# A change to a kernel

A Trainium2 kernel in raw Bass. Each change is traced through the code before it is run; then its result is given, and at the end why.

## The inputs

From the reference program:

~~~python
D_MODEL = 1024
BATCH = 1
SEQ = 256
DEPTH = 2
HEAD_DIM = 64
BLOCK = 128
LRU_WIDTH = D_MODEL // 2
LRU_BLOCKS = 8
LRU_BLOCK = LRU_WIDTH // LRU_BLOCKS
CONV_WIDTH = 4
LRU_C = 8.0
FOX_HEADS = (D_MODEL // 2) // HEAD_DIM
DIL_HEADS = (D_MODEL // 2) // HEAD_DIM
DIL_PATTERN = ((128, 1), (512, 4), (2048, 16))
SWA_Q_HEADS = (D_MODEL // 2) // HEAD_DIM
SWA_KV_HEADS = 2
SWA_WINDOW = 128
MEM_LEN = 256
XA_HEADS = 4
XA_HEAD_DIM = D_MODEL // XA_HEADS
D_FF = 4 * D_MODEL
ROPE_THETA = 10000.0
EPS = 1e-6
N_EVEN = (DEPTH + 1) // 2
N_ODD = DEPTH // 2
FOX_W = FOX_HEADS * HEAD_DIM
DIL_W = DIL_HEADS * HEAD_DIM
SWA_QW = SWA_Q_HEADS * HEAD_DIM
SWA_KW = SWA_KV_HEADS * HEAD_DIM
AB_IN = 2 * LRU_WIDTH + 3 * FOX_W + FOX_HEADS
AB_MIX = LRU_WIDTH + FOX_W
CD_IN = 3 * DIL_W + SWA_QW + 2 * SWA_KW
CD_MIX = DIL_W + SWA_QW
DEPTH_2 = 1
GRID_W = 64
N_Q_HEADS = 8
N_KV_HEADS = 2
ATTN_WIDTH = N_Q_HEADS * HEAD_DIM
KV_WIDTH = N_KV_HEADS * HEAD_DIM
Q_BLOCK = 128
DN_HEADS = 8
def setup_inputs(seed=0):
    out = dict(first_inputs(seed))
    for name, value in second_inputs(seed + 1).items():
        if name != "x":
            out[name + "_2"] = value
    return out
def setup_inputs(seed=0):
    import zlib
    import numpy as np
    out = dict(_drawn_inputs(seed))
    spreads = {}
    factors = {'lru_b_a': 8.0,
     'lru_b_i': 3.425,
     'cd_sink': 8.0,
     'xa_norm': 3.073,
     'b_ada_2': 5.005,
     'norm1_w_2': 3.358,
     'q_norm_w_2': 8.0,
     'k_norm_w_2': 8.0,
     'dn_norm_w_2': 7.719,
     'norm2_w_2': 3.332}
    for name, (base, spread) in spreads.items():
        noise = np.random.default_rng([zlib.crc32(name.encode()), seed]).standard_normal(out[name].shape)
        drawn = base * np.exp(spread * noise) if base else spread * noise
        out[name] = __import__('jax').numpy.asarray(drawn.astype(out[name].dtype))
    for name, factor in factors.items():
        out[name] = (out[name] * factor).astype(out[name].dtype)
    return out
~~~

## The kernel

This version passes the check below. Parts that the changes do not touch are left out, as marked.

~~~python
import itertools
import math
from contextlib import ExitStack
import numpy as np
import concourse.bass as bass
from concourse import mybir
F32 = mybir.dt.float32
ALU = mybir.AluOpType
ACT = mybir.ActivationFunctionType
AX = mybir.AxisListType
P = 128
S = 256
D = 1024
DC = D // P
TT = S // P
FF = 4096
FC = FF // P
HD = 64
# ... lines 19 to 24 left out
SLOTS = 6
UNIT = DC * 512
# ... lines 27 to 47 left out
        at, n = CONS[name]
# ... lines 49 to 105 left out
    for layer in range(2):
# ... lines 107 to 135 left out
def program(nc, a, out, plan):
    ctx = ExitStack()
    with ctx:
        def sb(name, n):
            return ctx.enter_context(nc.sbuf_tensor(name, [P, n], F32))
        def sem(name):
            return ctx.enter_context(nc.semaphore(name))
        ring = sb("ring", SLOTS * UNIT)
        xTt, hTt, side = sb("xT", DC * S), sb("hT", DC * S), sb("side", 2080)
        cols, cons, small_w = sb("cols", NCOL), sb("cons", NCON), sb("small_w", 64 + 256 + 128)
        arena, lru_w_, rtp = sb("arena", 13104), sb("lru_w", 1024), sb("root_pairs", 1024)
        more, rt, rs, sml = sb("more", 1280), sb("root", S), sb("rstd", S), sb("sml", 856)
        extra = sb("extra", UNIT)
        pb = ctx.enter_context(nc.psum_tensor("pb", [P, 8, 512], F32))
        def view(t, at, *shape):
            v = t[:, at:at + math.prod(shape)]
            if len(shape) == 2:
                return v.rearrange("p (a b) -> p a b", a=shape[0])
            if len(shape) == 3:
                return v.rearrange("p (a b c) -> p a b c", a=shape[0], b=shape[1])
            return v
        def col(name, i=0, n=1):
            at = COLS[name][0] + i
            return cols[:, at:at + n]
# ... lines 160 to 166 left out
        xT, hT, memT = view(xTt, 0, DC, S), view(hTt, 0, DC, S), view(side, 0, DC, S)
        qT, kT, vt, yT = (view(arena, 2048 * i, *((2, 1024) if i == 2 else (DC, S))) for i in range(4))
# ... lines 169 to 180 left out
        zk, rk = view(extra, 0, 2, S), view(extra, 512, 2, S)
        hid, hrelu = view(arena, 0, FC, S), view(more, 0, 2, 512)
# ... lines 183 to 185 left out
        uz = [more[:, S * i:S * (i + 1)] for i in range(4)]
        wsum = [view(arena, 10240, 4, S), view(arena, 11264, 4, S), view(arena, 12288, 3, S)]
        hsum = [view(hTt, 512 * i, 4, P) for i in range(4)]
        vw = [view(arena, 6144, 4, S), view(arena, 7168, 4, S), view(arena, 10240, 4, S)]
        mw = [view(arena, 10752, 4, S), view(arena, 11776, 4, S), view(lru_w_, 0, 4, S)]
# ... lines 191 to 196 stand in the diff
        cth, dzt = view(arena, 5120, 4, S), view(more, 0, 4, S)
        gq, gk, gv = view(side, 0, 4, S), view(arena, 3072, 2, S), view(arena, 3584, 2, P)
        ra2 = view(arena, 4096, 2, S)
        swapped2 = [view(arena, at, 2, S) for at in (4608, 9232, 9744)]
# ... lines 201 to 209 left out
        d_vf, d_vs, d_v2 = view(more, 0, 2, 8, HD), view(arena, 7168, 2, 8, HD), view(arena, 8192, 2, 8, HD)
# ... lines 211 to 237 left out
        GATES_AT = plan[2]
# ... lines 239 to 242 left out
        slot_of = [u % SLOTS for u in range(GATES_AT)] + [R0, R1, R0, R1, R0, R1, LSLOT, R0]
# ... lines 244 to 272 left out
        for e in range(NE):
            for j in range(NU):
                i = NU * e + j
                units.append((a["w_experts"][i], D, 512))
                slot_of.append(SLOTS + 3 if i == ONCE else SLOTS + 5 if i == TWICE else ESLOT[(i - (i > ONCE) - (i > TWICE)) % len(ESLOT)])
        nth = [slot_of[:u + 1].count(slot_of[u]) for u in range(len(units))]
        sga, sgd = view(ring, GSLOT * UNIT, DC, S), view(ring, GSLOT * UNIT + DC * S, DC, S)
        loaded = [sem(f"slot_loaded{i}") for i in range(SLOTS + 6)]
        halves_in, sums_begun = sem("halves_loaded"), sem("sums_begun")
        first_half_read, refill_half_in = sem("first_expert_half_read"), sem("refill_half_loaded")
        filled = [sem(f"bank_filled{i}") for i in range(8)]
        freed = [sem(f"bank_freed{i}") for i in range(8)]
        small_w_in, filler_ready = sem("small_weights_loaded"), sem("filler_rows")
        small_in, late_in, lru_w_in = sem("small_loaded"), sem("constants_loaded"), sem("lru_w_loaded")
        x_in, mem_in, out_sent = sem("x_loaded"), sem("mem_loaded"), sem("out_sent")
        hs_ready, raw_x_ready = sem("h_scaled"), sem("first_raw_rows")
        first_part = [sem(f"first_unit_part{i}_loaded") for i in range(3)]
        zq_ready, swapped = sem("queries_scaled"), sem("halves_swapped")
        mw_ready, mh_ready = sem("mixer_weights_summed"), sem("mixer_rows_summed")
# ... lines 292 to 297 stand in the diff
        sum_ready, raw_ready, raw_act = sem("squares_summed"), sem("raw_rows"), sem("raw_rows_scalar")
        mn_ready = sem("mem_normed")
        pads, uc_ready, gin_ready, gth_ready = sem("pads_zeroed"), sem("u_convolved"), sem("gelu_inner"), sem("gelu_tanh")
        hb_ready, ly_ready, la_ready = sem("half_biases"), sem("lru_exponent"), sem("lru_decay")
        lw_ready, lx_ready, lru_out = sem("lru_ratio"), sem("lru_root"), sem("lru_out")
# ... lines 303 to 325 left out
        dve_step, act_step = sem("dve_step"), sem("act_step")
# ... lines 327 to 334 left out
        marks = [0] * 8
# ... lines 336 to 338 left out
        HEADS = dict(STAGES)
        FIRST_HEAD = {}
        for _s, _h in STAGES:
            FIRST_HEAD[_s] = sum(HEADS[s] for s in FIRST_HEAD)
        CAUSAL = {"fox": "m_fox", "dil": "m_dil", "swa": "m_swa"}
        FOX = [("fox", p) for p in range(4)]
        CD = [(stage, p) for stage in ("dil", "swa") for p in range(4)]
        WIDE = ("xa0", "xa1")
        FINISHED = (0, 1, 2, 3, 6, 7, 4, 5)
        HALF = (slice(0, 4), slice(4, 8))
# ... lines 349 to 354 stand in the diff
        FIVE, THREE = ("k", "v0", "v1", "q0", "q1"), ("k", "q0", "q1")
        SUMS_OF_UP = {1: ("s1", "s3", "s2", "s4")}
        def sum_count(layer, i, which):
            return 4 * (7 * layer + i - 1) + SUMS_OF_UP.get(i, ("s1", "s2", "s3", "s4")).index(which) + 1
        def weight_sums(layer, which, n):
# ... lines 360 to 362 left out
        def block_of(layer, which):
            rows_ = kT if which == "k" else qT
            at_ = 4 * (which != "q0")
            return [rows_[:, at_ + 2 * f:at_ + 2 * f + 2, TOK[t]] for t in range(TT) for f in range(2)]
        ROTATED = [qT[:, 0:2, :], qT[:, 2:4, :], kT[:, 0:2, :], kT[:, 2:4, :], qT[:, 4:6, :], qT[:, 6:8, :], kT[:, 4:6, :]]
        def mixer_block(which):
            at_ = 4 if which == "kc" else 8
# ... lines 370 to 377 left out
        def raw(k):
            return (lru_w_, rtp)[k // 4][:, S * (k % 4):S * (k % 4) + S]
# ... lines 380 to 389 left out
        def copied(eng, *names):
            for name in names:
                b, _, use = fillings[name]
                eng.wait_ge(freed[b], use)
# ... lines 394 to 398 left out
        def first(item):
# ... lines 400 to 403 left out
        def _(pe):
            at, bank, hs = [0], [0], [0]
            def fill(name, b=None):
                if b is None:
                    b = bank[0]
                    bank[0] = (b + 1) % 4
                if taken[b]:
                    pe.wait_ge(freed[b], taken[b])
                taken[b] += 1
                fillings[name] = (b, None, taken[b])
                return pb[:, b, :]
            def mark(ins, name, complete=True, u=None):
                b, _, use = fillings[name]
                marks[b] += 1
                ins.then_inc(filled[b], 1)
                if complete:
                    fillings[name] = (b, marks[b], use)
                if u is not None:
                    unit_read[u] = (b, marks[b])
            def take():
                while at[0] in ada_units:
                    at[0] += 1
                u = at[0]
                at[0] += 1
                if u in (NDENSE + ESLOT.index(R0), NDENSE + ESLOT.index(GSLOT)):
                    pe.wait_ge(halves_in, 32)
                if u == NDENSE + TWICE + 1:
                    pe.wait_ge(refill_half_in, 16)
                if u < len(units) - 1:
                    pe.wait_ge(loaded[slot_of[u]], {SLOTS + 2: 32, SLOTS + 3: 48, SLOTS + 5: 96}.get(slot_of[u], 16) * nth[u])
                return slot_ap(u), u
# ... lines 435 to 454 left out
            def raw_columns(tag, norm_tag):
                n = FOLDED.index(norm_tag)
                def ready(i):
                    if norm_tag == "cd":
                        pe.wait_ge(raw_act, 4 + i + 1)
                    elif i % 2 == 0:
                        pe.wait_ge(raw_ready, 2 * n + i // 2 + 1)
# ... lines 462 to 504 left out
            def open_projection(tag):
                proj["w"] = [take(), take()]
                proj["tag"] = tag
                proj["banks"] = [fill(f"{tag}{b // 2}_{b % 2}", b) for b in range(4)]
            def project(k, half_=None, first=False, final=False):
                for c in range(DC) if half_ is None else range(4 * half_, 4 * half_ + 4):
                    w, u = proj["w"][c // 4]
                    last = nc.tensor.matmul(proj["banks"][c // 2][:, (c % 2) * S:(c % 2 + 1) * S],
                                            w[:, k, (c % 4) * P:(c % 4 + 1) * P], yT[:, k, :],
                                            start=first and c % 2 == 0, stop=final, skip_group_check=True)
                    if final and c % 2:
                        mark(last, f"{proj['tag']}{c // 4}_{c % 4 // 2}", u=u if c % 4 == 3 else None)
            def between_fox(h, part):
# ... lines 518 to 523 left out
                elif h < 6:
                    copied(pe, f"o{2 * (h - 4)}")
                    project(h, part)
                elif h + part == 7:
                    copied(pe, "o4")
                    project(6, h - 6)
            def lead_fox():
                open_projection("abo")
                pe.wait_ge(lru_out, 1)
                project(0, 0, first=True)
            def between_cd(g, part):
                if g == 1 and part == 1:
                    open_projection("cdo")
                if g >= 2 and (g + part) % 2 == 1:
# ... lines 538 to 548 stand in the diff
                    if p == 0:
                        ready[stage]()
                    ps = [fill(f"s{first(item) + e}", 4 + e) for e in range(2)]
                    last = [None, None]
                    for qb in range(2):
                        nk = P if qb == 0 else S
                        for e in range(2):
                            q = qT[half(e), p if stage != "swa" else 4 + p, qb * P:(qb + 1) * P]
                            k = kT[half(e), p if stage != "swa" else 4 + p // 2, 0:nk]
                            last[e] = mm(ps[e][:, qb * S:qb * S + nk], q, k, True, stage != "fox")
                        if stage == "fox":
                            for e in range(2):
                                at_ = HD * e + 2 * p + e
                                pick = ident[half(e), at_:at_ + 1].broadcast_to([HD, P])
# ... lines 563 to 574 left out
                def weigh(item):
                    stage, p = item
# ... lines 577 to 580 left out
                    at_ = [512 + HD * (p // 2) if stage == "swa" else HD * (2 * p + e) for e in range(2)]
# ... lines 582 to 610 left out
            def attention(stage, ready, between=None):
                h0, heads = FIRST_HEAD[stage], HEADS[stage]
                def values(h, kb):
                    return [vt[:, kb, 256 * h + P * j:256 * h + P * (j + 1)] for j in range(2)]
                def turn(h):
                    n = h0 + h
                    pe.wait_ge(pn_ready, n + 1)
                    ps = fill(f"t{n}", 6)
                    for kb in range(2):
                        for qb in range(2):
                            c = kb * S + qb * P
                            last = nc.tensor.transpose(ps[:, c:c + P], pr[:, n % 2, qb, kb * P:(kb + 1) * P], ident)
                    mark(last, f"t{n}")
                def weigh(h):
                    n = h0 + h
                    copied(pe, f"t{n}")
                    ps = fill(f"o{n}", 7)
                    for j in range(2):
                        o = ps[:, j * S:(j + 1) * S]
                        mm(o, values(h, 0)[j], pT[:, n % 2, 0:S], True, False)
                        last = mm(o, values(h, 1)[j], pT[:, n % 2, S:2 * S], False, True)
                    mark(last, f"o{n}")
                for h in range(heads):
                    if between is not None:
                        between(h, 0)
                    turn(h)
                    if h == 0:
                        ready()
                    if h + 2 < heads:
                        head_scores(stage, h + 2)
                    if between is not None:
                        between(h, 1)
                    weigh(h)
# ... lines 644 to 723 left out
            def down(e):
                copied(pe, f"ht{e}")
                ps = fill(f"dn{e}", 3)
                for m in range(2):
                    w, u = take()
                    for i in range(4):
                        f = 4 * m + i
                        if u == NDENSE + ONCE:
                            part = (w[0], w[1][:, 0:1024], w[1][:, 1024:2048], w[2])[i].rearrange("p (q n) -> p q n", q=4)
                        elif u != NDENSE + TWICE:
                            part = w[i // 2].rearrange("p (f q n) -> p f q n", f=2, q=4)[:, i % 2]
# ... lines 735 to 755 left out
            def down_by_features(e):
                copied(pe, f"ht{e}")
                for c in range(2):
                    w, u = take()
                    ps = fill(f"last{c}", 3 if c == 0 else 0)
                    for f in range(8):
                        if c == 1 and f % 2 == 0:
                            pe.wait_ge(last_part[f // 2], 16)
                        part = w[f // 4].rearrange("p (f q n) -> p f q n", f=4, q=4)[:, f % 4]
# ... lines 765 to 771 left out
            def begin_sums(quarters):
                for q in quarters:
                    for c in range(2):
                        last = nc.tensor.matmul(pb[:, 4 + q, c * S:(c + 1) * S], ident, xT[:, 4 * c + q, :], start=c == 0, stop=False,
                                                skip_group_check=True)
# ... lines 777 to 784 left out
            def first_unit():
# ... lines 786 to 789 left out
                for k in range(DC):
                    if k % 2 == 0:
                        if k < 6:
                            pe.wait_ge(first_part[k // 2], 16)
                        else:
                            pe.wait_ge(loaded[slot_of[u]], 16)
# ... lines 796 to 836 left out
            def cross_columns(layer, which, banks, middle=None):
                w, u = take()
                cross_unit[layer, which] = u
                m = [view(t, 0, 4, S) for t in (lru_w_, rtp)] if which == "k" else [hT[:, HALF[b_], :] for b_ in range(2)]
                n = 3 * layer + THREE.index(which)
                ps = {}
                place = {"1": (0, 0), "2": (0, 0), "4": (0, 1), "5": (1, 0), "3": (1, 0), "6": (2, 0), "7": (2, 1)}
                lhs = {"1": w[:, HALF[0], FEAT[0]], "5": vw[0], "6": vw[1], "7": w[:, HALF[0], FEAT[1]], "4": vw[2],
                       "2": w[:, HALF[1], FEAT[0]], "3": w[:, HALF[1], FEAT[1]]}
                rhs = {"1": m[0][:, :, TOK[0]], "5": vh[0], "6": vh[1], "7": vh[2], "4": m[1][:, :, TOK[1]],
                       "2": m[1][:, :, TOK[0]], "3": vh[3]}
                for x in "1567423":
                    b, side_ = place[x]
                    name = f"x{which}{layer}_{b}"
                    if x in "156":
                        ps[b] = fill(name, banks[b])
                    if x in "5674":
                        pe.wait_ge(vw_ready, weight_sums(layer, which, "5674".index(x) + 1))
                    if which != "q1" and x in "5673":
                        pe.wait_ge(vh_ready, 8 * layer + 4 * (which == "q0") + "5673".index(x) + 1)
                    if x == "4":
                        pe.wait_ge(q1_copied, n + 1)
                    if x == "3":
                        pe.wait_ge(out_ready, blocks_out_of(layer, which, 1))
                    for f in range(2):
                        for k in range(4):
                            if which == "q0" and x == "1" and f == 0:
                                pe.wait_ge(h_ready, (8, 32)[layer] + k + 1)
                            o = side_ * S + f * P
                            last = nc.tensor.matmul(ps[b][:, o:o + P], lhs[x][:, k, f * P:(f + 1) * P], rhs[x][:, k, :],
                                                    start=x in "156" and f == 0 and k == 0, stop=x not in "15" and k == 3,
                                                    skip_group_check=True)
                    mark(last, name, True, u if x == "3" else None)
                    product_done["cross", layer, which, x] = (banks[b], marks[banks[b]])
                    if x == "6" and middle is not None:
                        middle()
            def cross(layer):
                columns(f"xk{layer}_0_", raw, ready=lambda k: pe.wait_ge(mn_ready, 9 * layer + k + 1), banks=(5, 6))
                norm_of_sum(f"xa{layer}")
                cross_columns(layer, "k", (4, 7, 5))
                for i in range(2):
# ... lines 878 to 886 left out
                    for n, (j, l, r, sums, weights) in enumerate((((0, 0), "11", "11", 0, 0), ((3, 1), "12", "21", 0, 0),
# ... lines 888 to 896 left out
                        for k in range(4):
                            last = nc.tensor.matmul(pv[j[0]][:, FEAT[j[1]]], rows_[l](k), cols_[r](k),
                                                    start=k == 0 and n < 4, stop=k == 3, skip_group_check=True)
                        mark(last, f"pv{layer}_{i}_{j[0]}", True, u if n == 6 else None)
                        product_done["value", layer, i, n] = (pv_bank := fillings[f"pv{layer}_{i}_{j[0]}"][0], marks[pv_bank])
                hs[0] += 8
                cross_columns(layer, "q0", (0, 1, 2))
                stage = f"xa{layer}"
                def first_scores():
# ... lines 906 to 921 stand in the diff
                n = 7 * layer + i - 1
                banks = (4, 6, 5) if i % 2 == 0 else (0, 2, 1)
                ps = {}
                place = {"1": (0, 0), "2": (0, 0), "4": (0, 1), "5": (1, 0), "3": (1, 0), "6": (2, 0), "7": (2, 1)}
                lhs = {"1": w[:, HALF[0], FEAT[0]], "5": us1, "6": us2, "7": w[:, HALF[0], FEAT[1]], "4": w[:, HALF[1], FEAT[1]],
                       "2": w[:, HALF[1], FEAT[0]], "3": us4}
                rhs = {"1": hT[:, HALF[0], TOK[0]], "5": ut[0], "6": ut[1], "7": ut[2], "4": ut[3],
                       "2": hT[:, HALF[1], TOK[0]], "3": hT[:, HALF[1], TOK[1]]}
                for x in "1567423":
                    b, side_ = place[x]
# ... lines 932 to 942 left out
                    for f in range(2):
                        for k in range(4):
# ... lines 945 to 947 left out
                            last = nc.tensor.matmul(ps[b][:, o:o + P], lhs[x][:, k, f * P:(f + 1) * P], rhs[x][:, k, :],
                                                    start=x in "156" and f == 0 and k == 0, stop=x not in "15" and k == 3,
                                                    skip_group_check=True)
                    mark(last, name, True, u if x == "3" else None)
                    product_done["up", layer, i, x] = (banks[b], marks[banks[b]])
            def mlp(layer):
# ... lines 954 to 959 left out
                for i in range(8):
                    side_, g = divmod(i, 4)
# ... lines 962 to 973 left out
                    for n in order:
# ... lines 975 to 981 left out
                        for k in range(4):
                            last = nc.tensor.matmul(pq[j[0]][:, FEAT[j[1]]], rows_[l](k), cols_[r](k),
                                                    start=g == 0 and k == 0 and n < 4, stop=g == 3 and k == 3,
                                                    skip_group_check=True)
# ... lines 986 to 998 left out
            def mixer_columns(which, banks, middle=None):
# ... lines 1000 to 1003 left out
                place = {"1": (0, 0), "2": (0, 0), "4": (0, 1), "5": (1, 0), "3": (1, 0), "6": (2, 0), "7": (2, 1)}
                lhs = {"1": w[:, HALF[0], FEAT[0]], "5": mw[0], "6": mw[1], "7": w[:, HALF[0], FEAT[1]], "4": mw[2],
# ... lines 1006 to 1008 left out
                for x in "1567423":
                    b, side_ = place[x]
# ... lines 1011 to 1021 left out
                    for f in range(2):
                        for k in range(4):
# ... lines 1024 to 1026 left out
                            last = nc.tensor.matmul(ps[b][:, o:o + P], lhs[x][:, k, f * P:(f + 1) * P], rhs[x][:, k, :],
                                                    start=x in "156" and f == 0 and k == 0, stop=x not in "15" and k == 3,
                                                    skip_group_check=True)
# ... lines 1030 to 1108 left out
            def quarter(tag, w, c, u=None):
# ... lines 1110 to 1127 left out
            for d in range(2):
                for t in range(TT):
                    for e in range(2):
                        at_ = (2 * d + t) * P
# ... lines 1132 to 1462 left out
        def _(sp):
# ... lines 1464 to 1494 left out
            for u in order:
# ... lines 1496 to 1565 left out
                if u == 0:
                    for i in range(4):
                        part = slice(i * UNIT // 4, (i + 1) * UNIT // 4)
# ... lines 1569 to 1571 left out
                else:
                    for i in range(4):
                        part = slice(i * UNIT // 4, (i + 1) * UNIT // 4)
                        sp.dma_start(t[:, at:at + UNIT][:, part], w[:, part]).then_inc(last_part[i], 16)
# ... lines 1576 to 1590 left out
        def _(pool):
            b, done = product_done["mixer", "qd", "3"]
            pool.wait_ge(filled[b], done)
            pool.wait_ge(mn_ready, 9)
            for c in range(DC):
                nc.gpsimd.tensor_scalar(raw(c), memT[:, c, :], col("mem_norm1", c), None, ALU.mult).then_inc(mn_ready, 1)
# ... lines 1597 to 1601 left out
            pool.wait_ge(filled[b], m)
# ... lines 1603 to 1631 left out
        def _(act):
            def fn(o, i, f, **kw):
                return nc.scalar.activation(o, i, f, **kw)
            steps = [0]
            def link(ins):
                steps[0] += 1
                ins.then_inc(act_step, 1)
                act.wait_ge(act_step, steps[0])
            def copy(name, dst, src=lambda ps: ps, scale=1.0):
                ps, free = full(act, name)
                fn(dst, src(ps), ACT.Copy, scale=scale).then_inc(free, 1)
# ... lines 1643 to 1649 left out
            def pair_squares(tag, gain=None):
                for i in range(4):
                    copied(act, f"{tag}{i // 2}_{i % 2}")
                    if gain is not None:
                        fn(raw(2 * i + 1), xT[:, 2 * i + 1, :], ACT.Copy, scale=gain(2 * i + 1)).then_inc(raw_act, 1)
                    fn(sq[:, 2 * i:2 * i + 2, :], xT[:, 2 * i:2 * i + 2, :], ACT.Square).then_inc(norm_sq, 2)
# ... lines 1656 to 1673 left out
            def paired(items, out_of, more_=None, first_=None):
                def exps(item):
                    stage, p = item
                    for e in range(2):
# ... lines 1678 to 1682 left out
                        if stage == "swa":
                            ins = fn(es[:, e, :], nmx[:, e, :], ACT.Exp, bias=col("sink", 2 * p + e))
                        ins.then_inc(p_ready, 1)
                def turned(item):
                    for e in range(2):
                        copy(f"t{first(item) + e}", pT[:, e, 0:384], lambda ps: ps[:, 0:384])
# ... lines 1689 to 1691 left out
                for i, item in enumerate(items):
                    turned(item)
                    if i + 1 < len(items):
                        exps(items[i + 1])
                    copy(f"early{first(item)}", out_of(i)[:, 0:P], lambda ps: ps[:, 384:512])
# ... lines 1697 to 1703 stand in the diff
                    e = n % 2
                    act.wait_ge(mx_ready, n + 1)
                    ps, free = full(act, f"s{n}")
                    for qb in range(2):
                        ins = fn(pr[:, e, qb, :], pairs(ps)[:, qb, :], ACT.Exp, bias=nmx[:, e, qb:qb + 1],
                                 accum_out=den[:, e, qb:qb + 1])
                    ins.then_inc(free, 1)
                exps(0)
                exps(1)
                last_copy()
                for h in range(heads):
# ... lines 1715 to 1720 stand in the diff
                def exps(p):
                    for e in range(2):
                        n = h0 + 2 * p + e
                        probs, bias, total = grouped(p, e)
# ... lines 1725 to 1748 left out
            fn(csil, col("c", 0, 8), ACT.Tanh, scale=0.5).then_inc(c_tanh, 1)
# ... lines 1750 to 1780 left out
            def first_block(layer, which):
                b, m = product_done["cross", layer, which, "1"]
                act.wait_ge(filled[b], m)
                fn(block_of(layer, which)[1], pairs(pb[:, b, :])[:, 0, :].rearrange("p (f t) -> p f t", f=2), ACT.Copy).then_inc(q1_copied, 1)
            def last_block(layer, which):
                b, _, use = fillings[f"x{which}{layer}_0"]
                act.wait_ge(out_ready, blocks_out_of(layer, which, 2))
                fn(block_of(layer, which)[0], pairs(pb[:, b, :])[:, 0, :].rearrange("p (f t) -> p f t", f=2), ACT.Copy).then_inc(freed[b], 1)
            def cross(layer, added):
# ... lines 1790 to 1794 left out
                root(f"xa{layer}")
                first_block(layer, "k")
                last_block(layer, "k")
                for i in range(2):
                    b, m = product_done["value", layer, i, 0]
                    act.wait_ge(filled[b], m)
                    fn(vt[:, 0, 512 * i:512 * i + S], pb[:, b, 0:S], ACT.Copy).then_inc(vp_ready, 1)
# ... lines 1802 to 1808 stand in the diff
                def product(x):
                    b, m = product_done["up", layer, i, x]
                    act.wait_ge(filled[b], m)
                def relu(z, src, j=None):
                    ins = fn(z, src, ACT.Relu)
                    if j is None:
                        link(ins)
                    else:
                        b, _, use = fills[j]
                        ins.then_inc(freed[b], 1)
                        act.wait_ge(freed[b], use)
                def square(z, f, t):
                    fn(hid[:, 4 * i + 2 * f:4 * i + 2 * f + 2, TOK[t]], pairs(z), ACT.Square).then_inc(hid_ready, 1)
                product("1")
                act.wait_ge(hid_ready, hid_count(layer, i - 1))
                fn(uz[0], pb[:, fills[0][0], FEAT[0]], ACT.Copy).then_inc(p1_copied, 1)
# ... lines 1825 to 1835 left out
            def mlp(layer):
# ... lines 1837 to 1843 left out
                for i in range(2):
# ... lines 1845 to 1847 left out
                    act.wait_ge(filled[b], m)
                    ps = pb[:, b, :]
                    fn(quarters[0], ps[:, FEAT[0]], ACT.Copy).then_inc(q_copied, 1)
                    for c in FINISHED[4 * i:4 * i + 4]:
                        copied(act, f"dn{layer}_{c // 4}_{c % 4}")
                        if layer == 0:
                            fn(raw(c), xT[:, c, :], ACT.Copy, scale=col("cd_norm", c)).then_inc(raw_act, 1)
                            fn(sq[:, c, :], xT[:, c, :], ACT.Square).then_inc(norm_sq, 1)
                        else:
                            fn(sq[:, c, :], xT[:, c, :], ACT.Square)
                            fn(raw(c), xT[:, c, :], ACT.Square, scale=col("final_norm", c)).then_inc(norm_sq, 2)
# ... lines 1859 to 1861 left out
            def first_of_mixer(which, scale):
                b, m = product_done["mixer", which, "1"]
                act.wait_ge(filled[b], m)
                fn(mixer_block(which)[1], pb[:, b, FEAT[0]].rearrange("p (f t) -> p f t", f=2), ACT.Copy, scale=scale).then_inc(m1_copied, 1)
            def last_of_mixer(which, scale):
                b, _, use = fillings[f"cd_{which}0"]
                act.wait_ge(mout_ready, 2 * (MIXER.index(which) // 2) + 2)
                fn(mixer_block(which)[0], pb[:, b, FEAT[0]].rearrange("p (f t) -> p f t", f=2), ACT.Copy, scale=scale).then_inc(freed[b], 1)
            def swap_halves(r):
                for p in range(0, P, 32):
                    other = p + 32 if p % 64 == 0 else p - 32
                    z = zr[other:other + 32, 2 * r:2 * r + 2, :] if r < 6 else zk[other:other + 32]
                    fn(ROTATED[r][p:p + 32], z, ACT.Copy).then_inc(swapped, 1)
# ... lines 1875 to 1883 left out
            act.wait_ge(filled[b], m)
            fn(vt[:, 0, FEAT[0]], pb[:, b, FEAT[0]], ACT.Copy).then_inc(mv_copied, 1)
# ... lines 1886 to 1904 left out
            fn(raw(1), ps[:, 0:S], ACT.Sqrt, scale=1.0 / D, bias=eps).then_inc(free, 1)
# ... lines 1906 to 1928 left out
            fn(alog, col("a_log", 0, NE), ACT.Exp).then_inc(sp_exp, 1)
# ... lines 1930 to 2054 left out
        def _(dve):
            V = nc.vector
            steps = [0]
            def link(ins):
                steps[0] += 1
                ins.then_inc(dve_step, 1)
                dve.wait_ge(dve_step, steps[0])
# ... lines 2062 to 2076 left out
            def add(tag, gain=None):
                for i in range(4):
                    name = f"{tag}{i // 2}_{i % 2}"
                    ps, free = full(dve, name)
                    V.tensor_tensor(xT[:, 2 * i:2 * i + 2, :], xT[:, 2 * i:2 * i + 2, :], pairs(ps), ALU.add).then_inc(free, 1)
                    if gain is not None:
                        copied(dve, name)
                        V.tensor_scalar(raw(2 * i), xT[:, 2 * i, :], gain(2 * i), None, ALU.mult).then_inc(raw_ready, 1)
# ... lines 2085 to 2102 left out
            def paired(items, more_=None, behind=None):
                for i, item in enumerate(items):
                    stage, p = item
# ... lines 2106 to 2149 left out
            def attention(stage, between=None):
                h0, heads = FIRST_HEAD[stage], HEADS[stage]
                def row_max(h):
                    n = h0 + h
                    ps, free = full(dve, f"s{n}")
                    V.tensor_reduce(nmx[:, n % 2, :], pairs(ps), AX.X, ALU.max, negate=True).then_inc(mx_ready, 1)
                def scale(h):
                    n = h0 + h
                    e = n % 2
                    copied(dve, f"s{n}")
                    link(V.reciprocal(den[:, e, :], den[:, e, :]))
                    for qb in range(2):
                        ins = V.tensor_scalar(pr[:, e, qb, :], pr[:, e, qb, :], den[:, e, qb:qb + 1], None, ALU.mult)
                    ins.then_inc(pn_ready, 1)
                row_max(0)
                for h in range(heads):
                    if h + 1 < heads:
                        row_max(h + 1)
                    scale(h)
                    if between is not None:
                        between(h)
# ... lines 2171 to 2174 left out
            for c in range(DC):
                V.tensor_scalar(raw_x[:, c, :], xT[:, c, :], col("ab_norm", c), None, ALU.mult).then_inc(raw_x_ready, 1)
# ... lines 2177 to 2183 left out
            V.tensor_scalar(hbi, col("b_i", 0, 4), 0.5, None, ALU.mult).then_inc(hb_ready, 1)
# ... lines 2185 to 2196 left out
            V.tensor_scalar(fz[3], ps[0:8, 0:S], col("fox_b")[0:8, :], -1.0, ALU.add, ALU.mult).then_inc(free, 1)
# ... lines 2198 to 2231 left out
            for c in range(4):
                ins = V.tensor_tensor_scan(l_i[:, c, :], l_a[:, c, :], uc[:, c, :], 0.0, ALU.mult, ALU.add)
                link(ins)
                V.scalar_tensor_tensor(yT[:, c, :], l_i[:, c, :], 0.5, gt[:, c, :], ALU.mult, ALU.mult).then_inc(lru_out, 1)
# ... lines 2236 to 2242 left out
            for c in range(DC):
                V.scalar_tensor_tensor(raw(c), memT[:, c, :], col("mem_norm0", c), rs[:, :], ALU.mult, ALU.mult).then_inc(mn_ready, 1)
            add("abo")
            def cross(layer):
# ... lines 2247 to 2276 left out
                weight_sum(layer, "q1", 1)
                weight_sum(layer, "q1", 2)
                block_22(layer, "q0")
                weight_sum(layer, "q1", 3)
# ... lines 2281 to 2293 stand in the diff
                else:
                    b, done = product_done["cross", layer, which, x]
                dve.wait_ge(filled[b], done)
                return b
            def weight_sum(layer, which, n):
# ... lines 2299 to 2301 left out
                w11, w12, w21, w22 = (w[:, HALF[a_], FEAT[b_]] for a_ in range(2) for b_ in range(2))
                if n == 1:
                    dve.wait_ge(loaded[slot_of[u]], 16 * nth[u])
# ... lines 2305 to 2335 left out
            def product_of(b, side_):
                return pb[:, b, FEAT[side_]].rearrange("p (f t) -> p f t", f=2)
            def block_22(layer, which):
# ... lines 2339 to 2342 left out
                V.tensor_tensor(c21, c12, product_of(b, 1), ALU.add).then_inc(freed[b], 1)
                copied(dve, f"x{which}{layer}_2")
                b = after_product(layer, which, "5")
                V.tensor_tensor(c22, c21, product_of(b, 0), ALU.add).then_inc(out_ready, 1)
            def block_21(layer, which):
# ... lines 2348 to 2351 left out
                V.tensor_tensor(c21, c21, product_of(b, 1), ALU.subtract).then_inc(out_ready, 1)
            def block_12(layer, which):
                b = after_product(layer, which, "3")
                c12 = block_of(layer, which)[1]
                V.tensor_tensor(c12, c12, product_of(b, 0), ALU.add).then_inc(freed[b], 1)
            def collect_values(layer, i):
# ... lines 2358 to 2361 left out
                for n in (4, 5, 6):
                    b, done = product_done["value", layer, i, n]
                    dve.wait_ge(filled[b], done)
# ... lines 2365 to 2368 left out
                V.tensor_tensor(c21, c22, p[1][:, FEAT[0]], ALU.subtract).then_inc(v_ready, 1)
# ... lines 2370 to 2372 left out
                for j, b in enumerate(banks):
                    V.memset(spare[:, j:j + 1], 0.0).then_inc(freed[b], 1)
            def weigh_modulation(i, f):
                u = [v for v in ada_units if ada_units[v] == i][0]
                w = slot_ap(u)[:, f, :]
                if f == 0:
                    if i % 6 == 0:
                        dve.wait_ge(c_row_in, 16 * (i // 6 + 1))
                    dve.wait_ge(loaded[slot_of[u]], 16 * nth[u])
# ... lines 2382 to 2391 left out
            def up_product(layer, i, x):
                b, m = product_done["up", layer, i, x]
                dve.wait_ge(filled[b], m)
                return pb[:, b, FEAT[x in "47"]]
            def up_sum(layer, i, which):
                u = up_unit[layer, i]
                w = slot_ap(u)
                w11, w12, w21, w22 = (w[:, HALF[a_], FEAT[b_]] for a_ in range(2) for b_ in range(2))
                if which == "s1":
                    dve.wait_ge(loaded[slot_of[u]], 16 * nth[u])
                    if i > 1:
                        up_product(layer, i - 1, "5")
                    V.tensor_tensor(us1, w12, w22, ALU.add).then_inc(us_ready, 1)
                elif which == "s2":
# ... lines 2406 to 2408 left out
                    V.tensor_tensor(us2, us1, w11, ALU.subtract).then_inc(us_ready, 1)
                elif which == "s3":
                    V.tensor_tensor(w12, w11, w12, ALU.subtract).then_inc(us_ready, 1)
                else:
# ... lines 2413 to 2415 left out
                    V.tensor_tensor(us4, w21, us2, ALU.subtract).then_inc(us_ready, 1)
# ... lines 2417 to 2500 left out
            def prepare(layer, i):
# ... lines 2502 to 2515 left out
                w11, w12, w21, w22 = (w[:, HALF[a_], FEAT[b_]] for a_ in range(2) for b_ in range(2))
# ... lines 2517 to 2583 left out
            def mixer_sum(which, n):
# ... lines 2585 to 2587 left out
                w11, w12, w21, w22 = (w[:, HALF[a_], FEAT[b_]] for a_ in range(2) for b_ in range(2))
# ... lines 2589 to 3059 left out
        part = w[r0:r0 + nr, c0:c0 + ncol].reshape(nr // P, P, ncol).transpose(1, 0, 2)
# ... lines 3061 to 3071 left out
~~~

## The check

Each version is built for the chip and then run in the instruction-level simulator with its race detector on. The run must end, and the outputs must be finite and agree with the reference within bounds. A version can fail by a data race, a semaphore race, a deadlock, NaN or inf, wrong values, a read of memory that it has not written, or a refusal by the build. The simulator fills memory that was never written with NaN and refuses most reads of bytes that still belong to an earlier tile. The race detector takes semaphore waits and drains, with what follows from them, as order. Queue order serves between TensorE's matmuls and transposes, except in the row-tile case below; on another engine it does not order a compute instruction's write after an earlier compute instruction's read, whatever the distance. It also counts as data races, when nothing orders them, two engines on one PSUM bank and 32-partition quadrant, reads included; two matmuls from different row tiles of one tiling mode into one bank and quadrant; and two Pool instructions in which different Q7 cores both read or both write the same 16 partitions, the cores being counted from each operand's start partition. A wait on an engine's compute instruction covers its earlier compute instructions. Most reads of SBUF or PSUM bytes last written under another tensor's name are refused, padding included.

## Change 1, to the kernel above

~~~diff
--- before.py
+++ after.py
@@ -191,6 +191,9 @@
         mh = [view(more, 0, 4, P), view(more, 512, 4, P), view(rtp, 0, 4, P), view(rtp, 512, 4, P)]
         vh = [view(arena, 11264 + 512 * i, 4, P) for i in range(3)] + [view(more, 0, 4, P)]
         quarters = [more[:, S * i:S * (i + 1)] for i in range(4)]
+        ow = [[view(t, at, 4, S) for t, at in places] for places in (((extra, 0), (extra, 1024), (extra, 2048)),
+                                                                     ((extra, 3072), (hTt, 0), (hTt, 1024)))]
+        out_p1 = [more[:, 512:768], more[:, 768:1024]]
         cv, cp = view(arena, 0, 12, S), view(arena, 8192, 12, 260)
         dz = view(arena, 6144, 4, S)
         tA, tB = view(arena, 7168, 4, S), view(arena, 8192, 4, S)
@@ -292,6 +295,9 @@
         m1_copied, mout_ready = sem("mixer_first_product_copied"), sem("mixer_blocks")
         mv_copied, mv_ready = sem("mixer_value_copied"), sem("mixer_values")
         q1_copied, out_ready, g16_ready = sem("cross_first_product_copied"), sem("cross_blocks"), sem("query_norm_scaled")
+        ow_ready, oh_ready = sem("out_weights_summed"), sem("head_outputs_summed")
+        op_copied, o5_read = sem("out_first_product_copied"), sem("out_fifth_product_read")
+        o2_read = sem("out_second_product_read")
         vw_ready, vh_ready, vp_ready, v_ready = sem("value_weights_summed"), sem("memory_summed"), sem("value_copied"), sem("values")
         ws_ready, q_copied, q_ready = sem("weights_and_rows_summed"), sem("first_product_copied"), sem("quarters")
         norm_sq, h_ready = sem("norm_squares"), sem("h_ready")
@@ -349,6 +355,13 @@
         TOK = (slice(0, P), slice(P, S))
         FEAT = (slice(0, S), slice(S, 2 * S))
         product_done, down_unit, value_unit, up_unit = {}, {}, {}, {}
+        out_unit = {}
+        OUT_WEIGHTS = ((0, "T1"), (0, "T3"), (1, "T1"), (1, "T3"), (0, "T2"), (0, "T4"), (1, "T2"), (1, "T4"))
+        OUT_ROWS = ("S3", "S1", "S2", "S4")
+        def out_weights(layer, i, which):
+            return 8 * layer + OUT_WEIGHTS.index((i, which)) + 1
+        def out_rows(layer, which):
+            return 4 * layer + OUT_ROWS.index(which) + 1
         summed = {}
         cross_unit, mixer_unit = {}, {}
         MIXER = ("kc", "vc", "qd")
@@ -538,11 +551,42 @@
                     c = (g - 2) // 2
                     copied(pe, f"o{FIRST_HEAD['dil'] + 2 * c}")
                     project(c, 1 - part, first=c == 0)
-            def between_cross(stage, h, part):
-                if h and (h > 1 or part):
-                    k = 2 * (h - 1) - 1 + part
-                    copied(pe, f"o{FIRST_HEAD[stage] + k // 2}")
-                    project(k, first=k == 0)
+            def out_product(layer, i, x):
+                w, u = out_unit[layer, i]
+                y = [[yT[:, HALF[b_], TOK[t]] for b_ in range(2)] for t in range(TT)]
+                place = {"1": 0, "2": 0, "4": 0, "5": 1, "3": 1, "6": 2, "7": 2}
+                lhs = {"1": w[:, HALF[0], FEAT[0]], "2": w[:, HALF[1], FEAT[0]], "3": w[:, HALF[1], FEAT[1]], "4": ow[i][2],
+                       "5": ow[i][0], "6": ow[i][1], "7": w[:, HALF[0], FEAT[1]]}
+                rhs = {"1": y[0][0], "2": y[0][1], "3": vh[3], "4": y[1][1], "5": vh[0], "6": vh[1], "7": vh[2]}
+                side_ = x in "47"
+                name = f"xo{layer}_{i}_{place[x]}"
+                b = ((0, 4, 2), (3, 5, 1))[i][place[x]]
+                if x in "157":
+                    fill(name, b)
+                if x in "4567":
+                    pe.wait_ge(ow_ready, out_weights(layer, i, {"5": "T1", "6": "T2", "7": "T3", "4": "T4"}[x]))
+                if x in "3567":
+                    pe.wait_ge(oh_ready, out_rows(layer, {"5": "S1", "6": "S2", "7": "S3", "3": "S4"}[x]))
+                if x == "2":
+                    pe.wait_ge(op_copied, 2 * layer + i + 1)
+                if x == "4":
+                    pe.wait_ge(o2_read, 2 * layer + i + 1)
+                if x == "3":
+                    pe.wait_ge(o5_read, 2 * layer + i + 1)
+                for f in range(2):
+                    for k in range(4):
+                        o = side_ * S + f * P
+                        last = nc.tensor.matmul(pb[:, b, o:o + P], lhs[x][:, k, f * P:(f + 1) * P], rhs[x][:, k, :],
+                                                start=x in "157" and f == 0 and k == 0, stop=x not in "15" and k == 3,
+                                                skip_group_check=True)
+                mark(last, name, True, u if x == "3" else None)
+                product_done["out", layer, i, x] = (b, marks[b])
+            def between_cross(layer, h, part):
+                at_ = {(2, 1): (0, "1"), (3, 0): (0, "7"), (3, 1): (1, "1")}
+                if (h, part) == (2, 1):
+                    copied(pe, *(f"o{FIRST_HEAD[f'xa{layer}'] + j}" for j in range(2)))
+                if (h, part) in at_:
+                    out_product(layer, *at_[h, part])
             def paired(items, ready, between, lead, values):
                 def scores(item):
                     stage, p = item
@@ -906,16 +950,20 @@
                     copied(pe, *(f"{name}{layer}_{j}" for name in ("xk", "xq0") for j in range(2)), f"xk{layer}_0_0", f"xk{layer}_0_1")
                     head_scores(stage, 0)
                     head_scores(stage, 1)
-                cross_columns(layer, "q1", (3, 6, 7), first_scores)
+                cross_columns(layer, "q1", (6, 3, 7), first_scores)
                 def all_copied():
-                    open_projection(f"xo{layer}_")
+                    for i in range(2):
+                        out_unit[layer, i] = take()
                     pe.wait_ge(v_ready, 8 * (layer + 1))
                     copied(pe, f"xq1{layer}_0", f"xq1{layer}_1")
-                attention(stage, all_copied, lambda h, part: between_cross(stage, h, part))
-                project(5)
+                attention(stage, all_copied, lambda h, part: between_cross(layer, h, part))
+                out_product(layer, 1, "7")
                 copied(pe, *outs(stage))
-                project(6)
-                project(7, final=True)
+                for i in range(2):
+                    out_product(layer, i, "2")
+                for i in range(2):
+                    for x in "5643":
+                        out_product(layer, i, x)
             def up_columns(layer, i, ready):
                 w, u = take()
                 up_unit[layer, i] = u
@@ -1697,7 +1745,12 @@
                     copy(f"o{first(item)}", out_of(i)[:, P:S], lambda ps: ps[:, 384:512])
                     if more_ is not None:
                         more_(i)
-            def attention(stage, out_of, last_copy=None):
+            def first_outs(layer):
+                for i in range(2):
+                    b, m = product_done["out", layer, i, "1"]
+                    act.wait_ge(filled[b], m)
+                    fn(out_p1[i], pb[:, b, 0:S], ACT.Copy).then_inc(op_copied, 1)
+            def attention(stage, out_of, last_copy, first_outs_):
                 h0, heads = FIRST_HEAD[stage], HEADS[stage]
                 def exps(h):
                     n = h0 + h
@@ -1715,6 +1768,8 @@
                     if 0 < h < heads - 1:
                         exps(h + 1)
                     copy(f"t{h0 + h}", pT[:, (h0 + h) % 2, :])
+                    if h == heads - 1:
+                        first_outs_()
                     copy(f"o{h0 + h}", yT[:, 2 * h:2 * h + 2, :], pairs)
             def grouped_attention():
                 h0 = FIRST_HEAD["gqa"]
@@ -1802,7 +1857,7 @@
                 first_block(layer, "q0")
                 last_block(layer, "q0")
                 first_block(layer, "q1")
-                attention(f"xa{layer}", None, lambda: last_block(layer, "q1"))
+                attention(f"xa{layer}", None, lambda: last_block(layer, "q1"), lambda: first_outs(layer))
             def up_squares(layer, i):
                 n = 7 * layer + i - 1
                 fills = [fillings[f"up{layer}_{i}_{j}"] for j in range(3)]
@@ -2281,13 +2336,88 @@
                 block_21(layer, "q0")
                 weight_sum(layer, "q1", 4)
                 block_12(layer, "q0")
-                def last_queries(h):
+                heads_out = [f"o{FIRST_HEAD[f'xa{layer}'] + j}" for j in range(4)]
+                def behind_head(h):
                     if h == 0:
                         block_22(layer, "q1")
                         block_21(layer, "q1")
                         block_12(layer, "q1")
-                attention(f"xa{layer}", last_queries)
-                add(f"xo{layer}_", lambda c: col(f"mlp_norm{layer}", c))
+                    elif h == 1:
+                        out_weight(layer, 0, "T1")
+                        out_weight(layer, 0, "T3")
+                    elif h == 2:
+                        out_weight(layer, 1, "T1")
+                        copied(dve, *heads_out[0:2])
+                        out_row(layer, "S3")
+                attention(f"xa{layer}", behind_head)
+                out_weight(layer, 1, "T3")
+                for i in range(2):
+                    out_weight(layer, i, "T2")
+                    out_weight(layer, i, "T4")
+                copied(dve, *heads_out[2:4])
+                for which in ("S1", "S2", "S4"):
+                    out_row(layer, which)
+                for i in range(2):
+                    first_quarter(layer, i)
+                for i in range(2):
+                    other_quarters(layer, i, lambda c: col(f"mlp_norm{layer}", c))
+            def out_weight(layer, i, which):
+                w, u = out_unit[layer, i]
+                w11, w12, w21, w22 = (w[:, HALF[a_], FEAT[b_]] for a_ in range(2) for b_ in range(2))
+                if which == "T1":
+                    dve.wait_ge(loaded[slot_of[u]], 16 * nth[u])
+                else:
+                    dve.wait_ge(ow_ready, out_weights(layer, i, "T2" if which == "T4" else "T1"))
+                if which == "T1":
+                    ins = V.tensor_tensor(ow[i][0], w12, w11, ALU.subtract)
+                elif which == "T2":
+                    ins = V.tensor_tensor(ow[i][1], w22, ow[i][0], ALU.subtract)
+                elif which == "T3":
+                    ins = V.tensor_tensor(w12, w22, w12, ALU.subtract)
+                else:
+                    ins = V.tensor_tensor(ow[i][2], ow[i][1], w21, ALU.subtract)
+                ins.then_inc(ow_ready, 1)
+            def out_row(layer, which):
+                y11, y12, y21, y22 = (yT[:, HALF[b_], TOK[t]] for t in range(TT) for b_ in range(2))
+                if which in ("S2", "S4"):
+                    dve.wait_ge(oh_ready, out_rows(layer, "S1" if which == "S2" else "S2"))
+                if which == "S1":
+                    ins = V.tensor_tensor(vh[0], y21, y22, ALU.add)
+                elif which == "S2":
+                    ins = V.tensor_tensor(vh[1], vh[0], y11, ALU.subtract)
+                elif which == "S3":
+                    ins = V.tensor_tensor(vh[2], y11, y21, ALU.subtract)
+                else:
+                    ins = V.tensor_tensor(vh[3], y12, vh[1], ALU.subtract)
+                ins.then_inc(oh_ready, 1)
+            def out_done(layer, i, x):
+                b, m = product_done["out", layer, i, x]
+                dve.wait_ge(filled[b], m)
+                return b
+            def first_quarter(layer, i):
+                x00 = xT[:, 4 * i:4 * i + 2, TOK[0]]
+                b = out_done(layer, i, "2")
+                V.tensor_tensor(x00, x00, product_of(b, 0), ALU.add).then_inc(o2_read, 1)
+            def other_quarters(layer, i, gain):
+                x10, x11, x01 = (xT[:, 4 * i + 2 * f:4 * i + 2 * f + 2, TOK[t]] for f, t in ((1, 0), (1, 1), (0, 1)))
+                u = out_p1[i].rearrange("p (f t) -> p f t", f=2)
+                b = out_done(layer, i, "5")
+                V.tensor_tensor(x11, x11, product_of(b, 0), ALU.add).then_inc(o5_read, 1)
+                b = out_done(layer, i, "6")
+                dve.wait_ge(op_copied, 2 * layer + i + 1)
+                link(V.tensor_tensor(u, u, product_of(b, 0), ALU.add))
+                link(V.tensor_tensor(x10, x10, u, ALU.add))
+                V.tensor_tensor(u, u, product_of(b, 1), ALU.add).then_inc(freed[b], 1)
+                copied(dve, f"xo{layer}_{i}_2")
+                link(V.tensor_tensor(x01, x01, u, ALU.add))
+                dve.wait_ge(o5_read, 2 * layer + i + 1)
+                link(V.tensor_tensor(x11, x11, u, ALU.add))
+                for f, quarter, x, sign in ((0, x01, "4", ALU.subtract), (1, x10, "3", ALU.add)):
+                    b = out_done(layer, i, x)
+                    V.tensor_tensor(quarter, quarter, product_of(b, 1 - f), sign).then_inc(freed[b], 1)
+                    c = 4 * i + 2 * f
+                    copied(dve, f"xo{layer}_{i}_{f}")
+                    V.tensor_scalar(raw(c), xT[:, c, :], gain(c), None, ALU.mult).then_inc(raw_ready, 1)
             def after_product(layer, which, x):
                 if which[0] == "v":
                     b, done = product_done["value", layer, int(which[1]), (0, 4, 6, 1, 2, 3, 5)["1432567".index(x)]]
~~~

### Trace

1. Hunks in order.
 - Views: `ow[0]` = `extra` 0..3071; `ow[1]` = `extra` 3072..4095 and `hTt` 0..2047; `out_p1` = `more` 512..1023.
 - Five semaphores: `ow_ready`, `oh_ready`, `op_copied`, `o5_read`, `o2_read`.
 - `out_unit` and two count functions.
 - PE: `out_product` on banks (0,4,2) and (3,5,1), and a new `between_cross`.
 - PE: q1 banks (3,6,7) become (6,3,7); `all_copied` takes two units; the tail becomes seven products per unit.
 - ACT: `first_outs` runs before the last `o` copy; the signature and call of `attention` change.
 - DVE: weight sums, row sums and quarter sums replace `add(f"xo{layer}_")`.

2. Algebra. `y[t][b]` gives A11, A12, A21, A22 by token half and feature half.
 - T1 = w12-w11, T2 = w22-T1, T3 = w22-w12, T4 = T2-w21.
 - S1 = y21+y22, S2 = S1-y11, S3 = y11-y21, S4 = y12-S2.
 - Products 1, 2, 3, 4 are A11·w11, A12·w21, S4·w22, A22·T4; 5, 6, 7 are S·T with indices 1, 2, 3.
 - Targets: C11 = P1+P2; C12 = P1+P6+P5+P3; C21 = P1+P6+P7-P4; C22 = P1+P6+P7+P5.
 - `x00` takes the bank holding P1+P2. `x11` takes P5, then u after P7. `x10` takes u = P1+P6, then the bank holding P5+P3. `x01` takes u after P7, then subtracts P4. Feature half 1 with token half 0 is indeed C12. All four agree.

3. Does accumulation see the right written-bits? Product 1 starts at f=0, k=0 and clears the whole bank; its f=1 columns overwrite. Product 2 has `start` false and adds to P1. Product 4 goes to columns 256..511, whose bits product 1 cleared, so it overwrites. Product 7 starts bank 2 (or 1) at side 1 before product 6 overwrites side 0; "157" holds 7 and not 6, matching issue order 7 then 6. Product 3 adds to P5. The Trainium skill's PSUM page states this whole-bank clear and per-column overwrite.

4. Can two engines meet in one bank? Bank 0, layer 0: PE writes P1; ACT waits `filled` and copies it, raising `op_copied` to 1; PE's product 2 waits for 1; DVE waits on product 2 and raises `o2_read`; PE's product 4 waits for 1. Bank 4: P5, DVE read, `o5_read` 1, then product 3. Bank 2: DVE reads only after product 6, which follows 7. Unit 1 uses value 2 of each, in the same order on ACT and DVE. Layer 1 uses 3 and 4. No pair is open.

5. Are `freed` counts right? Place 2 is freed once by the u+P7 add, place 0 by the "4" subtract, place 1 by the "3" add. Each is filled once, by products 7, 1 and 5. Names `xo0_0_0`, `xo0_0_1`, `xo0_1_0`, `xo0_1_1` are the ones `pair_squares` forms from its tag. Pair i%2 = f, and the freeing add finishes that pair. `x00` was finished earlier on DVE, so the wait covers it. `raw_ready` gets 2+2 = 4 steps for chunks 0, 2, 4, 6, as `add` gave.

6. DVE's own hazards. T3 overwrites w12, which T1 reads: it waits `out_weights(...,"T1")`, 1 for unit 0 and 3 for unit 1. T2 waits the same; T4 waits T2's, 5 or 7. Issue order is exactly `OUT_WEIGHTS`. Rows go S3, S1, S2, S4 with waits on S1 and S2. `x10`'s read of u is linked before u is rewritten; `x01` waits `copied(..._2)`; `x11` waits `o5_read` and is linked. `raw(c)` waits `copied`; its `x00` part is ordered through PE's product 4, which waited `o2_read`. This matters, since the Vector page warns that same-engine queue order does not make a read after write safe.

7. Deadlock? PE at (2,1) needs o0 and o1, weighed already. At (3,0) product 7 needs T3 count 2 and S3 count 1. DVE issues those behind heads 1 and 2, before `scale(3)`, needing only loads and o0, o1. ACT's `first_outs` after t3 needs product 1 of unit 1, issued at (3,1) before `weigh(3)`. The tail's second 3 waits `o5_read` 2, after DVE finishes unit 0, whose products are issued earlier. No cycle.

8. The q1 bank swap: `turn(0)` now waits for bank 6 from `last_block`, which needs DVE's block_22 and block_21 behind head 0. Those need scores 0 and 1 (issued in `middle`) and the q1 products before `turn(0)`. It closes. Bank 3 is freed by `block_12`, before product 1 of unit 1 at (3,1). Value-bank assignments are left out; each `fill` waits anyway.

9. Buffer reuse. `vh[2]` gets S3 while q1 might read it? `block_12(layer,"q1")` waited for product 3, after 7, and the last read of `vh[3]`. `hTt` is overwritten by T2 and T4 of unit 1 after attention, hence after q1's reads. `out_p1`: ACT writes after product 1; the MLP's reuse of `more` follows rows that need `raw_ready`.

10. Does `sq` alias `hTt`? ACT squares unit 0's chunks while PE may still read `ow[1]` there. Its definition is left out. In the kernel, `hsum` fills all of `hTt` during the down products while ACT writes `sq` for the first finished half, so that placement would conflict already; nothing printed puts `sq` there.

11. Slot release: `unit_read` is marked at product 3, after 4, which waited T4. DVE's reads and the in-place T3 thus precede any refill. `extra` also serves `zk`, `rk` in the mixer, on the far side of the chain of products. Whether a unit is ever loaded into `extra` during a cross layer is left out; `slot_of` for `u < GATES_AT` uses only `u % SLOTS`, ring slots.

12. Operands: every DVE add has at most one PSUM input; all views start at partition 0; matmul shapes are 128×128. `out_unit` is filled in PE's pass before DVE's closures run. Earlier writers exist for every new read.

13. Forecast: no fault follows from the printed lines. The riskiest access is product 4 landing in the bank DVE reads for C11, closed by `pe.wait_ge(o2_read, 2 * layer + i + 1)`. The residual risk is unseen use of `extra`. A pass is forecast.

Verdict before the run: it passes the check (chance of passing: 80 in 100).

### Result

The version passed the check. It also gave the right result on a Trainium2 chip.

## Why change 1 passed

A near version failed with a data race:

~~~text
PsumBankConflict: PSUM bank conflict (core 0): PE WRITE(pb) and the earlier DVE READ(pb) both use PSUM bank 0, partitions 0-31, and nothing orders them: the earlier instruction is DVE instruction #295 and engine PE is only synchronized with DVE instructions through #293.
Prior Instruction I-9108 : DVE TensorTensor wait:S[bank_filled0]>=12 out=[dt.float32@xT_set:[[2048, 128], [256, 2], [1, 128]]] in=[dt.float32@xT_set:[[2048, 128], [256, 2], [1, 128]], dt.float32@pb_set:[[4096, 128], [1, 256]]] op=AluOpType.add  update:S[dve_step]++1
[cut]
~~~

From that version to this one:

~~~diff
--- before.py
+++ after.py
@@ -298,4 +298,5 @@
         ow_ready, oh_ready = sem("out_weights_summed"), sem("head_outputs_summed")
         op_copied, o5_read = sem("out_first_product_copied"), sem("out_fifth_product_read")
+        o2_read = sem("out_second_product_read")
         vw_ready, vh_ready, vp_ready, v_ready = sem("value_weights_summed"), sem("memory_summed"), sem("value_copied"), sem("values")
         ws_ready, q_copied, q_ready = sem("weights_and_rows_summed"), sem("first_product_copied"), sem("quarters")
@@ -569,4 +570,6 @@
                 if x == "2":
                     pe.wait_ge(op_copied, 2 * layer + i + 1)
+                if x == "4":
+                    pe.wait_ge(o2_read, 2 * layer + i + 1)
                 if x == "3":
                     pe.wait_ge(o5_read, 2 * layer + i + 1)
@@ -2395,5 +2398,5 @@
                 x00 = xT[:, 4 * i:4 * i + 2, TOK[0]]
                 b = out_done(layer, i, "2")
-                link(V.tensor_tensor(x00, x00, product_of(b, 0), ALU.add))
+                V.tensor_tensor(x00, x00, product_of(b, 0), ALU.add).then_inc(o2_read, 1)
             def other_quarters(layer, i, gain):
                 x10, x11, x01 = (xT[:, 4 * i + 2 * f:4 * i + 2 * f + 2, TOK[t]] for f, t in ((1, 0), (1, 1), (0, 1)))
~~~

The rule comes from the check: two engines on one PSUM bank and quadrant conflict, reads included, even at disjoint columns. The PSUM page calls the same pairing a chip hazard.

The closest call is bank 0. Product 1 and product 2 build columns 0 to 255. DVE reads them in `first_quarter`, and PE then writes product 4 to columns 256 to 511 of the same bank. Product 4 also waits on `ow_ready`, but T4 is issued before the quarter add, so that wait says nothing about the read. `pe.wait_ge(o2_read, 2 * layer + i + 1)` covers it, fed by `.then_inc(o2_read, 1)` on the add. Unit 1 has the same shape in bank 3.

The near version lacked both. Its add used `link`, which raises `dve_step`, a semaphore on which DVE alone is seen to wait. The message shows that add: a TensorTensor reading 256 PSUM columns of bank 0, updating `dve_step`, numbered 295, with PE synchronized only through 293. Likely 293 is S2, which product 6 waits on, 294 is S4, and the PE write is product 4; the cut message does not name it.

The other reads between two matmuls into one bank have their own waits: `op_copied` before product 2, for ACT's copy out of the same bank 0 or 3, and `o5_read` before product 3, for DVE's read of bank 4 or 5.

The trace in hindsight. The forecast was right. Step 4 decided it, and step 13 named the very wait that the near version lacks.

Step 1 is false in "the tail becomes seven products per unit": seven is the total per unit. After attention unit 0 issues five (2, 5, 6, 4, 3) and unit 1 six (7, 2, 5, 6, 4, 3); the other three run between heads.

Step 10 guessed where `sq` lies, step 11 how `extra` is used elsewhere, step 9 how the MLP reuses `more`, and step 8 left value banks to `fill`. Step 12 asserts "Earlier writers exist for every new read" without listing them. The clean run settles these for this version.

To carry over. When a PSUM bank is read by another engine between two matmuls into it, check that the later matmul is ordered after that read, as by a wait on the read or on a later compute instruction of the reader, even if its columns differ; a wait on an earlier instruction of the reader does not cover it.
